# A change to a kernel

A Trainium2 kernel in Tile. Each change is traced through the code before it is run; then its result is given, and at the end why.

## The inputs

From the reference program:

~~~python
D_MODEL = 1024
BATCH = 1
SEQ = 512
DEPTH = 2
DEC_BATCH = 8
DEC_SEQ = 1
PAST_LEN = 2048
PAGE_SIZE = 128
N_A_LAYERS = DEPTH // 2
N_B_LAYERS = DEPTH - N_A_LAYERS
EXPAND = 2
MIX_WIDTH = EXPAND * D_MODEL
HGRN_HEAD_DIM = 128
HGRN_HEADS = MIX_WIDTH // HGRN_HEAD_DIM
CHUNK = 16
HEAD_DIM = 64
N_Q_HEADS = MIX_WIDTH // HEAD_DIM
KV_HEADS = N_Q_HEADS // 8
Q_PER_KV = N_Q_HEADS // KV_HEADS
WINDOW = 128
ROT_DIM = HEAD_DIM // 4
ROPE_THETA = 500000.0
PLE_DIM = 256
EPS = 1e-6
ATTN_SCALE = HEAD_DIM ** -0.5
kernel_name = "yoco_hgrn2_swa_sink_step"
_drawn_inputs = setup_inputs
def setup_inputs(seed: int = 0) -> dict:
    key = jax.random.key(seed)
    ks = jax.random.split(key, 20)
    f32 = jnp.float32
    w_buf = min(WINDOW, PAST_LEN)
    def nrm(k, shape, scale=1.0):
        return jax.random.normal(k, shape, f32) * scale
    return {
        "x_prompt": nrm(ks[0], (BATCH, SEQ, D_MODEL)),
        "x_sample": nrm(ks[1], (DEC_BATCH, DEC_SEQ, D_MODEL)),
        "p_prompt": nrm(ks[2], (DEPTH, BATCH, SEQ, PLE_DIM)),
        "p_sample": nrm(ks[3], (DEPTH, DEC_BATCH, DEC_SEQ, PLE_DIM)),
        "state_hgrn": nrm(ks[4], (N_A_LAYERS, DEC_BATCH, HGRN_HEADS, HGRN_HEAD_DIM, HGRN_HEAD_DIM), 0.5),
        "cache_k": nrm(ks[5], (DEC_BATCH, w_buf, KV_HEADS, HEAD_DIM)),
        "cache_v": nrm(ks[6], (DEC_BATCH, w_buf, KV_HEADS, HEAD_DIM)),
        "pre_norm_g": 1.0 + nrm(ks[7], (DEPTH, D_MODEL), 0.02),
        "post_norm_g": 1.0 + nrm(ks[8], (DEPTH, D_MODEL), 0.02),
        "w_in_a": nrm(ks[9], (N_A_LAYERS, D_MODEL, 4 * MIX_WIDTH), D_MODEL ** -0.5),
        "lb_logits": nrm(ks[10], (N_A_LAYERS + 1, MIX_WIDTH)),
        "onorm_a": 1.0 + nrm(ks[11], (N_A_LAYERS, MIX_WIDTH), 0.02),
        "w_out_a": nrm(ks[12], (N_A_LAYERS, MIX_WIDTH, D_MODEL), MIX_WIDTH ** -0.5),
        "kv_norm_g": 1.0 + nrm(ks[13], (D_MODEL,), 0.02),
        "w_kv": nrm(ks[14], (D_MODEL, 2 * KV_HEADS * HEAD_DIM), D_MODEL ** -0.5),
        "w_in_b": nrm(ks[15], (N_B_LAYERS, D_MODEL, 2 * MIX_WIDTH), D_MODEL ** -0.5),
        "sinks": nrm(ks[16], (N_B_LAYERS, N_Q_HEADS), 0.5),
        "w_out_b": nrm(ks[17], (N_B_LAYERS, MIX_WIDTH, D_MODEL), MIX_WIDTH ** -0.5),
        "w_pe": nrm(ks[18], (DEPTH, PLE_DIM, D_MODEL), PLE_DIM ** -0.5),
        "w_pg": nrm(ks[19], (DEPTH, D_MODEL, D_MODEL), D_MODEL ** -0.5),
    }
def setup_inputs(seed=0):
    import zlib
    import numpy as np
    out = dict(_drawn_inputs(seed))
    spreads = {}
    factors = {'post_norm_g': 2.779, 'onorm_a': 3.311, 'kv_norm_g': 2.742, 'sinks': 6.779}
    for name, (base, spread) in spreads.items():
        noise = np.random.default_rng([zlib.crc32(name.encode()), seed]).standard_normal(out[name].shape)
        drawn = base * np.exp(spread * noise) if base else spread * noise
        out[name] = __import__('jax').numpy.asarray(drawn.astype(out[name].dtype))
    for name, factor in factors.items():
        out[name] = (out[name] * factor).astype(out[name].dtype)
    return out
~~~

## The kernel

This version passes the check below. Parts that the changes do not touch are left out, as marked.

~~~python
from contextlib import ExitStack
import numpy as np
import concourse.bass as bass
import concourse.tile as tile
from concourse import mybir
from concourse._compat import with_exitstack
F32 = mybir.dt.float32
F32R = mybir.dt.float32r
I32 = mybir.dt.int32
AF = mybir.ActivationFunctionType
ALU = mybir.AluOpType
AX = mybir.AxisListType
PSUM = bass.MemoryType.PSUM
DRAM = bass.MemoryType.DRAM
P = 128
D_MODEL = 1024
KC = D_MODEL // P
SEQ = 512
NB = 8
T = SEQ + NB
TH = T // 2
NCH = SEQ // P
HEADS = 16
KVH = 4
HD = 64
EPS = 1e-6
SCALE = HD ** -0.5
NEG = -1.0e30
SWAP = list(range(8, 16)) + list(range(0, 8)) + list(range(16, 32))
PRE0, PRE1, POST0, POST1, KVG, ONORM, LB0, LB1 = 0, 8, 16, 24, 32, 40, 56, 72
class Tile128:
    def __init__(self, src, kc, xs, evac, before=None):
        self.src, self.kc, self.xs, self.evac, self.before = src, kc, xs, evac, before
class Step:
    def __init__(self, tc, ins, outs, pools):
        self.tc, self.nc = tc, tc.nc
        self.i, self.o = ins, outs
        self.cp, self.wp, self.ap, self.pj, self.ph, self.dp = pools
        self.sp = None
        self.Kh = None
        self.sides = []
        self.n = 0
    def name(self, s):
        self.n += 1
        return f"{s}_{self.n}"
    def act(self, tag, bufs, dtype=F32, cols=T):
        return self.ap.tile([P, cols], dtype, name=self.name(tag), tag=tag, bufs=bufs)
    def x_(self, dtype=F32):
        return self.act("x", 8, dtype)
    def xr_(self, dtype=F32, cols=T):
        return self.act("xr", 8, dtype, cols)
    def g_(self, dtype=F32, cols=T):
        return self.act("g", 16, dtype, cols)
    def xs_(self, dtype=F32R):
        return self.act("xs", 16, dtype)
    def og_(self):
        return self.act("og", 12, F32R)
    def tmp_(self, dtype=F32, cols=T):
        return self.act("tmp", 3, dtype, cols)
    def small(self, tag, shape, bufs=2, dtype=F32):
        return self.sp.tile(shape, dtype, name=self.name(tag), tag=tag, bufs=bufs)
    def bank(self):
        return self.ph.tile([P, 512], F32, name=self.name("ph"), tag="ph")
    def pair(self):
        return self.pj.tile([P, 2, 512], F32, name=self.name("pj"), tag="pj")
    def consts(self):
        nc, cp, i = self.nc, self.cp, self.i
        self.vec = cp.tile([P, 88], F32, name="vec")
        nc.sync.dma_start(self.vec, i["vec"])
        self.ident = cp.tile([P, P], F32, name="ident")
        nc.sync.dma_start(self.ident, i["ident"])
        self.ones = cp.tile([P, 1], F32, name="ones")
        nc.vector.memset(self.ones, 1.0)
        self.mhalf = cp.tile([P, 8], F32, name="mhalf")
        nc.gpsimd.memset(self.mhalf, -0.5)
    def more_consts(self):
        nc, cp, i = self.nc, self.cp, self.i
        self.lmask = cp.tile([P, 7, 64], I32, name="lmask")
        nc.sync.dma_start(self.lmask.rearrange("p a b -> p (a b)"), i["lmask"])
        self.amask = cp.tile([P, 256], F32, name="amask")
        nc.sync.dma_start(self.amask, i["amask"])
        self.sinkb = cp.tile([P, 32], F32, name="sinkb")
        nc.sync.dma_start(self.sinkb, i["sinkb"])
        self.sinks = cp.tile([64, KVH], F32, name="sinks")
        nc.sync.dma_start(self.sinks, i["sinks"])
    def lower_bounds(self):
        nc, cp, v = self.nc, self.cp, self.vec
        l0, l1 = v[:, LB0 : LB0 + 16], v[:, LB1 : LB1 + 16]
        m = cp.tile([P, 16], F32, name="lbm")
        nc.vector.tensor_tensor(m, l0, l1, op=ALU.max)
        d = cp.tile([P, 32], F32, name="lbd")
        nc.vector.tensor_tensor(d[:, :16], l0, m, op=ALU.subtract)
        nc.vector.tensor_tensor(d[:, 16:], l1, m, op=ALU.subtract)
        e = cp.tile([P, 32], F32, name="lbe")
        nc.scalar.activation(e, d, AF.Exp)
        s = cp.tile([P, 16], F32, name="lbs")
        nc.vector.tensor_tensor(s, e[:, :16], e[:, 16:], op=ALU.add)
        nc.vector.reciprocal(s, s)
        self.lb = cp.tile([P, 16], F32, name="lb")
        nc.vector.tensor_tensor(self.lb, e[:, :16], s, op=ALU.mult)
        self.omlb = cp.tile([P, 16], F32, name="omlb")
        nc.vector.tensor_scalar(self.omlb, self.lb, -1.0, 1.0, op0=ALU.mult, op1=ALU.add)
    def launch(self, gen, lag=1):
        self.sides.append([lag, gen])
    def tick(self):
        for s in list(self.sides):
            s[0] -= 1
            if s[0] <= 0:
                lag = next(s[1], None)
                if lag is None:
                    self.sides.remove(s)
                else:
                    s[0] = lag
    def stream(self, tiles):
        loaded, ready = {}, {}
        n = len(tiles)
        def load(i):
            if i < n and i not in loaded:
                t = tiles[i]
                raw = self.wp.tile([P, KC * P], F32, name=self.name("wr"), tag="wr", bufs=3)
                self.nc.sync.dma_start(raw[:, : t.kc * P], t.src)
                loaded[i] = raw
        def halves(i):
            if i < n and i not in ready:
                load(i)
                ready[i] = self.halves(loaded[i], tiles[i].kc)
        for i, t in enumerate(tiles):
            halves(i)
            load(i + 1)
            load(i + 2)
            if t.before:
                while not t.before():
                    assert self.sides
                    self.tick()
            ps = self.pair()
            w = ready.pop(i)
            for k in range(t.kc):
                while len(t.xs) <= k:
                    assert self.sides
                    self.tick()
                self.mm(ps, w, k, t.xs[k], k == 0, k == t.kc - 1)
                if k == min(2, t.kc - 1):
                    halves(i + 1)
                if k < t.kc - 1:
                    self.tick()
            t.evac(ps)
            self.tick()
        while self.sides:
            self.tick()
    def halves(self, raw, kc):
        nc, wp = self.nc, self.wp
        n = kc * P
        hi = wp.tile([P, KC * P], F32R, name=self.name("wh"), tag="wh", bufs=2)
        nc.scalar.copy(hi[:, :n], raw[:, :n])
        lo = wp.tile([P, KC * P], F32R, name=self.name("wl"), tag="wl", bufs=2)
        nc.vector.tensor_tensor(lo[:, :n], raw[:, :n], hi[:, :n].bitcast(F32), op=ALU.subtract)
        return hi, lo
    def mm(self, ps, w, k, x, start, stop):
        nc = self.nc
        hi, lo = w
        xh, xl = x
        sl = slice(k * P, (k + 1) * P)
        seq = ((hi, xh), (lo, xh), (hi, xl))
        for n, (a, b) in enumerate(seq):
            for h in range(2):
                nc.tensor.matmul(
                    ps[:, h, :TH],
                    a[:, sl],
                    b[:, h * TH : (h + 1) * TH],
                    start=start and n == 0,
                    stop=stop and n == 2,
                )
    @staticmethod
    def flat(ps):
        return ps[:, :, :TH]
    @staticmethod
    def two(t):
        return t.rearrange("p (a b) -> p a b", a=2)
    def split(self, x, tag):
        nc = self.nc
        hi, lo = tag(F32R), tag(F32R)
        nc.scalar.copy(hi, x)
        nc.vector.tensor_tensor(lo, x, hi.bitcast(F32), op=ALU.subtract)
        return hi, lo
    def square_into(self, acc, x, first):
        nc = self.nc
        if first:
            nc.scalar.activation(acc, x, AF.Square)
            return
        sq = self.tmp_()
        nc.scalar.activation(sq, x, AF.Square)
        nc.vector.tensor_tensor(acc, acc, sq, op=ALU.add)
    def rsqrt_small(self, ps, rows, cols, n, tag):
        nc = self.nc
        ms = self.small(tag + "m", [P, 8])
        nc.vector.tensor_scalar(ms[:rows, :cols], ps, 1.0 / n, EPS, op0=ALU.mult, op1=ALU.add)
        r = self.small(tag + "r", [P, 8])
        nc.gpsimd.tensor_tensor(r[:rows, :cols], ms[:rows, :cols], self.mhalf[:rows, :cols], op=ALU.pow)
        return r
    def rstd(self, acc):
        nc = self.nc
        ps = self.bank()
# ... lines 203 to 215 left out
        R = self.act("R", 1)
        nc.scalar.copy(R[:, :SEQ], pb)
        nc.scalar.copy(R[:, SEQ:], p8[:, :NB])
        return R
    def embed_parts(self, layer):
        nc = self.nc
        out = []
        for k in range(2):
            t = self.g_()
            nc.sync.dma_start(t, self.i["pT"][layer, k])
            out.append(self.split(t, self.g_))
        return out
    def embed(self, layer, store):
        nc = self.nc
        xs = []
        def before():
            if not xs:
                xs.extend(self.embed_parts(layer))
            return True
        def evac(m):
            def f(ps):
                t = self.tmp_()
                nc.scalar.copy(self.two(t), self.flat(ps))
                nc.sync.dma_start(store[m], t)
            return f
        return [Tile128(self.i["w_pe"][layer, m], 2, xs, evac(m), before) for m in range(KC)]
    def residual(self, layer, mix, acc, res, hs, xs):
        nc = self.nc
        post = POST0 if layer == 0 else POST1
        R = yield from self.rstd(acc())
        for c in range(KC):
            h = res[c]
            t = self.tmp_()
            nc.vector.scalar_tensor_tensor(
                t, mix[c], self.vec[:, post + c : post + c + 1], R, op0=ALU.mult, op1=ALU.mult
            )
            nc.gpsimd.tensor_tensor(h, h, t, op=ALU.add)
            xs.append(self.split(h, self.xs_))
            hs.append(h)
            yield 1
    def gates(self, layer, hs, xs, store, finish):
        nc = self.nc
        def evac(m):
            def f(ps):
                pe = self.tmp_()
                nc.sync.dma_start(pe, store[m])
                s = self.tmp_()
                nc.scalar.activation(self.two(s), self.flat(ps), AF.Sigmoid)
                nc.vector.tensor_tensor(s, s, pe, op=ALU.mult)
                nc.vector.tensor_tensor(hs[m], hs[m], s, op=ALU.add)
                finish(m, hs[m])
            return f
        return [Tile128(self.i["w_pg"][layer, m], KC, xs, evac(m)) for m in range(KC)]
    def out_tiles(self, src, parts, before, mix, first, last, after):
        nc = self.nc
        xs = []
        def start():
            if not xs and before():
                xs.extend(parts())
            return bool(xs)
        def evac(m):
            def f(ps):
                if first:
                    mix[m] = self.x_()
                    nc.scalar.copy(self.two(mix[m]), self.flat(ps))
                else:
                    nc.vector.tensor_tensor(self.two(mix[m]), self.two(mix[m]), self.flat(ps), op=ALU.add)
                if last:
                    if m == 0:
                        self.acc = self.act("acc", 1)
                    self.square_into(self.acc, mix[m], m == 0)
                    if m == KC - 1:
                        after()
            return f
        n = src(0).shape[-1] // P
        return [Tile128(src(m), n, xs, evac(m), start) for m in range(KC)]
    def proj_a(self, h, xs, st, done):
        nc = self.nc
        def silu(key):
            def evac(ps):
                s = self.tmp_()
                nc.scalar.activation(self.two(s), self.flat(ps), AF.Sigmoid)
                st[key] = self.g_()
                nc.vector.tensor_tensor(self.two(st[key]), self.two(s), self.flat(ps), op=ALU.mult)
            return evac
        def forget(ps):
            s = self.tmp_()
            nc.scalar.activation(self.two(s), self.flat(ps), AF.Sigmoid)
            st["f"] = self.g_()
            nc.vector.tensor_scalar(
                st["f"], s, self.omlb[:, h : h + 1], self.lb[:, h : h + 1], op0=ALU.mult, op1=ALU.add
            )
            st["k"] = self.g_()
            nc.vector.tensor_scalar(st["k"], st["f"], -1.0, 1.0, op0=ALU.mult, op1=ALU.add)
        def value(ps):
            st["v"] = self.g_()
            nc.scalar.copy(self.two(st["v"]), self.flat(ps))
        gate = silu("z")
        def last(ps):
            gate(ps)
            done()
        evs = (silu("q"), forget, value, last)
        return [Tile128(self.i["w_in_a"][n * HEADS + h], KC, xs, ev) for n, ev in enumerate(evs)]
    def transposes(self, src, dst):
        nc = self.nc
        ps = self.bank()
        for c in range(NCH):
            nc.tensor.transpose(ps[:, c * P : (c + 1) * P], src[:, c * P : (c + 1) * P], self.ident)
        nc.scalar.copy(dst, ps)
    def sample_a(self, h, st, osg, slot):
        nc = self.nc
        d = self.dp.tile([3, P, NB], F32, name=self.name("sd"), tag="sd", bufs=3)
        for n, key in enumerate(("f", "k", "q")):
            nc.sync.dma_start(d[n], st[key][:, SEQ:])
        big = lambda: self.small("sb", [P, P, NB], 5)
        S = big()
        nc.sync.dma_start(S.rearrange("p a b -> p (a b)"), self.i["state"][h])
        fb, kb, qb = big(), big(), big()
        for n, t in enumerate((fb, kb, qb)):
            nc.sync.dma_start(
                t.rearrange("p a b -> p (a b)"),
                d[n].rearrange("a b -> (a b)").unsqueeze(0).to_broadcast([P, P * NB]),
            )
        yield 8
        v = st["v"][:, SEQ:].unsqueeze(1).to_broadcast([P, P, NB])
        nc.gpsimd.tensor_tensor(S, S, fb, op=ALU.mult)
        nc.gpsimd.tensor_tensor(kb, kb, v, op=ALU.mult)
        nc.gpsimd.tensor_tensor(S, S, kb, op=ALU.add)
        nc.sync.dma_start(self.o["st_s"][h], S.rearrange("p a b -> p (a b)"))
        nc.gpsimd.tensor_tensor(qb, S, qb, op=ALU.mult)
        yield 14
        nc.vector.tensor_reduce(osg[:, slot], qb.rearrange("p a b -> p b a"), AX.X, ALU.add)
        st["so"] = True
    def hgrn(self, h, st, osg, slot):
        nc = self.nc
        q, f, k, v = st["q"], st["f"], st["k"], st["v"]
        Tb = self.small("hT", [P, SEQ], 2)
        Tm, at, Ts = f[:, :SEQ], 0, []
        for lev in range(7):
            Ts.append(Tm.rearrange("p (b u) -> p b u", u=2))
            n2 = SEQ >> (lev + 1)
            Tm = Tb[:, at : at + n2]
            at += n2
            nc.gpsimd.tensor_tensor(Tm, Ts[-1][:, :, 0], Ts[-1][:, :, 1], op=ALU.mult)
        Q = self.xr_(cols=SEQ)
# ... lines 361 to 365 left out
        AT = self.xr_(cols=SEQ)
        ps = self.bank()
# ... lines 368 to 432 left out
        S = self.small("hS", [P, SEQ], 1)
# ... lines 434 to 456 left out
        on = self.tmp_(cols=SEQ)
# ... lines 458 to 471 left out
        hi, lo = (self.og_(), self.og_()) if h < 14 else (self.xs_(), self.xs_())
# ... lines 473 to 477 left out
        st["zs"] = zs
    def sample_norm(self, sts, osg):
        nc = self.nc
        n = len(sts) * NB
        o = osg.rearrange("p a b -> p (a b)")[:, :n]
        sq = self.small("nq", [P, 32])
        nc.scalar.activation(sq[:, :n], o, AF.Square)
        ps = self.bank()
        nc.tensor.matmul(ps[:n, 0:1], sq[:, :n], self.ones, start=True, stop=True)
        r = self.rsqrt_small(ps[:n, 0:1], n, 1, P, "nn")
        yield 4
        pb = self.bank()
        nc.tensor.matmul(pb[:, :n], r[:n, 0:1].to_broadcast([n, P]), self.ident[:n, :n], start=True, stop=True)
        u = self.small("nu", [P, 32])
        nc.vector.tensor_tensor(u[:, :n], o, pb[:, :n], op=ALU.mult)
        for a, st in enumerate(sts):
            w = u[:, a * NB : (a + 1) * NB]
            hi, lo = st["og"]
            nc.vector.tensor_tensor(w, w, st["zs"], op=ALU.mult)
            nc.scalar.copy(hi[:, SEQ:], w)
            nc.vector.tensor_tensor(lo[:, SEQ:], w, hi[:, SEQ:].bitcast(F32), op=ALU.subtract)
            st["done"] = True
    def rope(self, ps, C, S, out):
        nc = self.nc
        a = self.tmp_()
        nc.vector.tensor_tensor(self.two(a), self.flat(ps), self.two(C), op=ALU.mult)
        b = self.tmp_()
        nc.vector.stream_shuffle(self.two(b), self.flat(ps), mask=SWAP)
        nc.gpsimd.tensor_tensor(b, b, S, op=ALU.mult)
        nc.vector.tensor_tensor(out, a, b, op=ALU.add)
    def keys_values(self, kvx):
        nc = self.nc
        self.ks = [self.cp.tile([P, NB], F32, name=f"ks{n}") for n in range(2)]
        self.vs = self.cp.tile([NB, KVH * HD], F32, name="vs")
        def first():
            if not self.Kh:
                self.Kh = [self.xr_(F32R, SEQ) for n in range(KVH)]
                self.Kl = [self.xr_(F32R, SEQ) for n in range(KVH)]
        def key(j):
            def evac(ps):
                k = self.x_()
                self.rope(ps, self.CR, self.SR, k)
                first()
                nc.sync.dma_start(self.o["ck"][j], k[:, SEQ - P : SEQ])
                nc.sync.dma_start(self.o["ck_s"][j], k[:, SEQ:])
                nc.scalar.copy(self.ks[j], k[:, SEQ:])
                hi, lo = self.split(k, self.x_)
                for a in range(2):
                    n = 2 * j + a
                    src = slice(a * HD, (a + 1) * HD)
                    for b in range(2):
                        dst = slice(b * HD, (b + 1) * HD)
                        nc.scalar.copy(self.Kh[n][dst], hi[src, :SEQ].bitcast(F32))
                        nc.vector.tensor_copy(self.Kl[n][dst], lo[src, :SEQ].bitcast(F32))
            return evac
        def value(j):
            def evac(ps):
                v = self.x_()
                nc.vector.tensor_tensor(self.two(v), self.flat(ps), self.two(self.R), op=ALU.mult)
                if j == 0:
                    self.V = [self.small(f"V{n}", [P, KVH, 2 * HD], 1, F32R) for n in range(NCH)]
                pt = self.bank()
                for c in range(NCH):
                    nc.tensor.transpose(pt[:, c * P : (c + 1) * P], v[:, c * P : (c + 1) * P], self.ident)
                for c in range(NCH):
                    vt = pt[:, c * P : (c + 1) * P].rearrange("p (n d) -> p n d", n=2)
                    V = self.V[c][:, 2 * j : 2 * j + 2]
                    nc.scalar.copy(V[:, :, :HD], vt)
                    nc.vector.tensor_tensor(V[:, :, HD:], vt, V[:, :, :HD].bitcast(F32), op=ALU.subtract)
                    if c == NCH - 1:
                        vo = self.small("vo", [P, P], 1)
                        nc.scalar.copy(vo, pt[:, c * P : (c + 1) * P])
                        nc.sync.dma_start(self.o["cv"][:, j * P : (j + 1) * P], vo)
                p8 = self.bank()
                nc.tensor.transpose(p8[:NB, :P], v[:, SEQ:], self.ident)
                nc.scalar.copy(self.vs[:, j * P : (j + 1) * P], p8[:NB, :P])
                if j == 1:
                    nc.sync.dma_start(self.o["cv_s"], self.vs)
            return evac
        evs = (key(0), key(1), value(0), value(1))
        return [Tile128(self.i["w_kv"][n], KC, kvx, ev) for n, ev in enumerate(evs)]
    def unit_proj(self, u, xs, st, queried, done):
        nc = self.nc
        kvh = u // 2
        rows = slice((kvh % 2) * HD, (kvh % 2 + 1) * HD)
        st["Q"], st["z"], st["og"] = [], [], []
        def query(c):
            def evac(ps):
                q = self.tmp_()
                self.rope(ps, self.C, self.S, q)
                for a in range(2):
                    s = self.g_(F32R)
                    me = slice(a * HD, (a + 1) * HD)
                    other = slice((1 - a) * HD, (2 - a) * HD)
                    nc.scalar.copy(s[me, :SEQ], q[me, :SEQ])
                    nc.vector.tensor_tensor(
                        s[other, :SEQ], q[me, :SEQ], s[me, :SEQ].bitcast(F32), op=ALU.subtract
                    )
                    st["Q"].append(s)
                    g = (u % 2) * 4 + 2 * c + a
                    nc.scalar.copy(st["qs"][rows, :, g], q[me, SEQ:])
                if c == 1:
                    queried()
            return evac
        def gate(c):
            def evac(ps):
                t = self.tmp_()
                nc.scalar.activation(self.two(t), self.flat(ps), AF.Tanh, scale=0.5)
                z = self.g_()
                nc.vector.scalar_tensor_tensor(
                    self.two(z), self.two(t), 1.0, self.flat(ps), op0=ALU.add, op1=ALU.mult
                )
                st["z"].append(z)
                if c == 1:
                    done()
            return evac
        def before():
            if not st["Q"]:
                if u % 2 == 0:
                    self.qs = self.small("qs", [P, NB, 8], 2)
                st["qs"] = self.qs
            return True
        w = self.i["w_in_b"]
        return [Tile128(w[2 * u + c], KC, xs, query(c), before) for c in range(2)] + [
            Tile128(w[16 + 2 * u + c], KC, xs, gate(c)) for c in range(2)
        ]
    def og_b(self, u, st):
        if not st["og"]:
            new = self.og_ if u < 7 else self.xs_
            st["og"].extend((new(), new()) for c in range(2))
        return st["og"]
    def unit_attn(self, u, st):
        osb = self.small("ao", [P, 2, SEQ], 2)
        for n in range(NCH):
            self.launch(self.block(u, st, n, osb))
            yield 11
    def block(self, u, st, n, osb):
        nc = self.nc
        kvh = u // 2
        keys = P if n == 0 else 2 * P
        k0 = 0 if n == 0 else (n - 1) * P
        mask = self.amask[:, P:] if n == 0 else self.amask
        W = self.small("aw", [P, 4, 2 * P], 2)
        rm = self.small("am", [P, 4])
# ... lines 622 to 647 left out
        den = self.small("ad", [P, 4])
        for j in range(4):
            nc.scalar.activation(
# ... lines 651 to 654 left out
                scale=SCALE,
                accum_out=den[:, j : j + 1],
            )
        nc.scalar.activation(es, es, AF.Exp)
        yield 4
        nc.vector.tensor_tensor(den, den, es, op=ALU.add)
        nc.vector.reciprocal(den, den)
        for j in range(4):
            nc.vector.tensor_scalar(W[:, j, :keys], W[:, j, :keys], den[:, j : j + 1], None, op0=ALU.mult)
        yield 3
        parts = []
        for kc in range(keys // P):
            pt = self.bank()
            for pos, j in enumerate((0, 2, 1, 3)):
                nc.tensor.transpose(pt[:, pos * P : (pos + 1) * P], W[:, j, kc * P : (kc + 1) * P], self.ident)
            hi = self.g_(F32R, SEQ)
            nc.scalar.copy(hi, pt)
            lo = self.g_(F32R, SEQ)
            nc.vector.tensor_tensor(lo, pt, hi.bitcast(F32), op=ALU.subtract)
            parts += [(kc, hi), (kc, lo)]
            yield 2
        yield 2
        po = self.bank()
        for x, (kc, pp) in enumerate(parts):
            V = self.V[k0 // P + kc][:, kvh]
# ... lines 680 to 694 left out
        for c, (hi, lo) in enumerate(self.og_b(u, st)):
# ... lines 696 to 709 left out
        vc = self.small("vc", [P, NB, HD], 1)
        nc.sync.dma_start(vc.rearrange("p a b -> p (a b)")[1:], self.i["vC"][kvh, 1:])
        nc.sync.dma_start(vc[0:1].rearrange("p a b -> p (a b)"), self.vs[:, kvh * HD : (kvh + 1) * HD])
        ps = self.bank()
# ... lines 714 to 729 left out
        den = self.small("bd", [64, 1])
        nc.scalar.activation(w, p2[:64, :P], AF.Exp, bias=rm, scale=SCALE, accum_out=den)
        nc.vector.tensor_tensor(den, den, es, op=ALU.add)
        nc.vector.reciprocal(den, den)
        nc.vector.tensor_scalar(w, w, den, None, op0=ALU.mult)
# ... lines 735 to 759 left out
    def pre_norm(self, xs, gain, out):
        nc = self.nc
        acc = self.act("acc", 1)
        for c in range(KC):
            self.square_into(acc, xs[c], c == 0)
            if c % 2:
                yield 1
        R = yield from self.rstd(acc)
        for c in range(KC):
            u = self.tmp_()
            nc.vector.scalar_tensor_tensor(
                u, xs[c], self.vec[:, gain + c : gain + c + 1], R, op0=ALU.mult, op1=ALU.mult
            )
            out.append(self.split(u, self.xs_))
            yield 1
    def kv_norm(self, res, out):
        nc = self.nc
        R = self.R = yield from self.rstd(self.acc1)
        self.CR, self.SR = self.x_(), self.x_()
        nc.vector.tensor_tensor(self.CR, self.C, R, op=ALU.mult)
        nc.gpsimd.tensor_tensor(self.SR, self.S, R, op=ALU.mult)
        yield 1
        for c in range(KC):
            u = self.tmp_()
            nc.vector.scalar_tensor_tensor(
                u, res[c], self.vec[:, PRE1 + c : PRE1 + c + 1], R, op0=ALU.mult, op1=ALU.mult
            )
            out.append(self.split(u, self.xs_))
            yield 3
    def run(self):
        nc, i, o = self.nc, self.i, self.o
        pe = [self.dp.tile([KC, P, T], F32, name=f"pe{n}") for n in range(2)]
        hd = self.dp.tile([KC, P, T], F32, name="hd")
        spA = self.tc.tile_pool(name="spA", bufs=1)
        self.sp = spA.__enter__()
        self.consts()
        tiles = []
        xn, h1, h1x, kvx, qx, h3, h3x = [], [], [], [], [], [], []
        e0, e1 = self.embed(0, pe[0]), self.embed(1, pe[1])
        x0 = []
        begin = e0[0].before
        def first():
            if not x0:
                begin()
                for c in range(KC):
                    t = self.x_()
                    nc.sync.dma_start(t, i["xT"][c])
                    x0.append(t)
                self.launch(self.pre_norm(x0, PRE0, xn))
                self.lower_bounds()
                self.more_consts()
            return True
        e0[0].before = first
        tiles += e0
        sts = [{} for _ in range(HEADS)]
        mix, mix1 = [None] * KC, [None] * KC
        osgs = {}
        groups = {6: (0, 1, 2, 3), 10: (4, 5, 6, 7), 16: (8, 9, 10, 11), 17: (12, 13), 18: (14,), 19: (15,)}
        member = {h: (g, n) for g, hs in groups.items() for n, h in enumerate(hs)}
        res = []
        def tail0():
            for c in range(KC):
                t = self.xr_()
                nc.sync.dma_start(t, i["xT"][c])
                res.append(t)
            self.launch(self.residual(0, mix, lambda: self.acc, res, h1, h1x))
        def out_a(g):
            hs = groups[g]
            def before():
                mine = [sts[h] for h in hs]
                if all("og" in s and "so" in s for s in mine) and "norm" not in mine[0]:
                    mine[0]["norm"] = True
                    self.launch(self.sample_norm(mine, osgs[g]))
                return all("done" in s for s in mine)
            a = (hs[0] % 4) * P
            src = lambda m: i["w_out_a"][hs[0] // 4, m, :, a : a + len(hs) * P]
            parts = lambda: [sts[h]["og"] for h in hs]
            return self.out_tiles(src, parts, before, mix, g == 6, g == 19, tail0)
        def done_a(h):
            def f():
                g, n = member[h]
                if n == 0:
                    osgs[g] = self.small("os", [P, 4, NB], 3)
                self.launch(self.hgrn(h, sts[h], osgs[g], n))
            return f
        for h in range(HEADS):
            tiles += self.proj_a(h, xn, sts[h], done_a(h))
            if h + 1 in groups:
                tiles += out_a(h + 1)
        for g in (17, 18, 19):
            tiles += out_a(g)
        tiles += e1
        def finish0(m, h):
            if m == 0:
                spA.__exit__(None, None, None)
                self.spB = self.tc.tile_pool(name="spB", bufs=1)
                self.sp = self.spB.__enter__()
                self.acc1 = self.act("acc", 1)
                self.C = self.cp.tile([P, T], F32, name="ropeC")
                nc.sync.dma_start(self.C, i["ropeC"])
                self.S = self.cp.tile([P, T], F32, name="ropeS")
                nc.sync.dma_start(self.S, i["ropeS"])
            g = self.vec[:, KVG + m : KVG + m + 1]
            hi, lo = self.g_(F32R), self.g_(F32R)
            nc.scalar.activation(hi, h, AF.Copy, scale=g)
            nc.vector.scalar_tensor_tensor(lo, h, g, hi.bitcast(F32), op0=ALU.mult, op1=ALU.subtract)
            kvx.append((hi, lo))
            self.square_into(self.acc1, h, m == 0)
            nc.sync.dma_start(hd[m], h)
            if m == KC - 1:
                self.launch(self.kv_norm(h1, qx))
        tiles += self.gates(0, h1, h1x, pe[0], finish0)
        tiles += self.keys_values(kvx)
        us = [{} for _ in range(8)]
        ogroups = {4: (0, 1), 6: (2, 3), 8: (4, 5), 9: (6,), 10: (7,)}
        res1 = []
        def tail1():
            for c in range(KC):
                t = self.g_()
                nc.sync.dma_start(t, hd[c])
                res1.append(t)
            self.launch(self.residual(1, mix1, lambda: self.acc, res1, h3, h3x))
        def out_b(g):
            mine = ogroups[g]
            a = (mine[0] % 2) * 2 * P
            src = lambda m: i["w_out_b"][mine[0] // 2, m, :, a : a + len(mine) * 2 * P]
            before = lambda: all("attn" in us[u] and "sample" in us[u] for u in mine)
            parts = lambda: [p for u in mine for p in us[u]["og"]]
            return self.out_tiles(src, parts, before, mix1, g == 4, g == 10, tail1)
        for u in range(8):
            queried = lambda u=u: self.launch(self.sample_b(u // 2, us[u - 1 : u + 1])) if u % 2 else None
            done = lambda u=u: self.launch(self.unit_attn(u, us[u]))
            tiles += self.unit_proj(u, qx, us[u], queried, done)
            if u + 1 in ogroups:
                tiles += out_b(u + 1)
        tiles += out_b(9) + out_b(10)
        def finish1(m, h):
            nc.sync.dma_start(o["yT"][m], h)
        tiles += self.gates(1, h3, h3x, pe[1], finish1)
        self.stream(tiles)
        self.spB.__exit__(None, None, None)
@with_exitstack
def tile_step(ctx: ExitStack, tc: tile.TileContext, ins: dict, outs: dict):
    cp = ctx.enter_context(tc.tile_pool(name="cp", bufs=1))
    wp = ctx.enter_context(tc.tile_pool(name="wp", bufs=2))
    ap = ctx.enter_context(tc.tile_pool(name="ap", bufs=1))
    dp = ctx.enter_context(tc.tile_pool(name="dp", bufs=1, space=DRAM))
    pj = ctx.enter_context(tc.tile_pool(name="pj", bufs=2, space=PSUM))
    ph = ctx.enter_context(tc.tile_pool(name="ph", bufs=4, space=PSUM))
    Step(tc, ins, outs, (cp, wp, ap, pj, ph, dp)).run()
def constants():
# ... lines 911 to 923 left out
    C = np.ones((HD, T), f)
    S = np.zeros((HD, T), f)
# ... lines 926 to 928 left out
    return {
# ... lines 930 to 932 left out
        "ropeC": np.concatenate([C, C], 0),
        "ropeS": np.concatenate([S, S], 0),
    }
def tiles(w, kc):
    K, M = w.shape[-2:]
    r = w.reshape(w.shape[:-2] + (K // (kc * P), kc, P, M // P, P))
    n = r.ndim
    lead = tuple(range(n - 5))
    r = r.transpose(lead + (n - 5, n - 2, n - 3, n - 4, n - 1))
    return r.reshape(r.shape[:-2] + (kc * P,))
def lay(inp):
    cols = lambda v: v.reshape(-1, P).T
    x = np.concatenate([inp["x_prompt"][0], inp["x_sample"][:, 0]], 0)
    p = np.concatenate([inp["p_prompt"][:, 0], inp["p_sample"][:, :, 0]], 1)
    ck, cv = inp["cache_k"], inp["cache_v"]
    sk = inp["sinks"][0]
    a = {
        "xT": x.T.reshape(KC, P, T),
        "pT": p.transpose(0, 2, 1).reshape(2, 2, P, T),
        "w_in_a": tiles(inp["w_in_a"][0], KC)[0],
        "w_out_a": tiles(inp["w_out_a"][0], 4),
        "w_kv": tiles(inp["w_kv"], KC)[0],
        "w_in_b": tiles(inp["w_in_b"][0], KC)[0],
        "w_out_b": tiles(inp["w_out_b"][0], 4),
        "w_pe": tiles(inp["w_pe"], 2)[:, 0],
        "w_pg": tiles(inp["w_pg"], KC)[:, 0],
        "vec": np.concatenate(
            [
                cols(inp["pre_norm_g"][0]),
                cols(inp["pre_norm_g"][1]),
                cols(inp["post_norm_g"][0]),
                cols(inp["post_norm_g"][1]),
                cols(inp["kv_norm_g"]),
                cols(inp["onorm_a"][0]),
                cols(inp["lb_logits"][0]),
                cols(inp["lb_logits"][1]),
            ],
            1,
        ),
        "state": inp["state_hgrn"][0].transpose(1, 3, 2, 0).reshape(HEADS, P, P * NB),
        "kT": ck.transpose(2, 3, 0, 1).reshape(2, P, NB * P),
        "vC": cv.transpose(2, 1, 0, 3).reshape(KVH, P, NB * HD),
        "sinkb": np.broadcast_to(sk[None, :], (P, 32)),
        "sinks": np.broadcast_to(sk.reshape(KVH, 8).T[None], (NB, 8, KVH)).reshape(64, KVH),
    }
    a.update(constants())
    return {k: np.ascontiguousarray(v) for k, v in a.items()}
OUTS = {
# ... lines 981 to 988 left out
def kernel(**inputs):
# ... lines 990 to 993 left out
    ins = {
        k: nc.dram_tensor(f"in_{k}", v.shape, mybir.dt.from_np(v.dtype), kind="ExternalInput").ap()
        for k, v in arrays.items()
    }
    outs = {k: nc.dram_tensor(f"out_{k}", s, F32, kind="ExternalOutput").ap() for k, s in OUTS.items()}
# ... lines 999 to 1010 left out
    return tuple(np.ascontiguousarray(t) for t in outs)
~~~

## The check

Each version is built for the chip and then run in the instruction-level simulator with its race detector on. The run must end, and the outputs must be finite and agree with the reference within bounds. A version can fail by a data race, a semaphore race, a deadlock, NaN or inf, wrong values, a read of memory that it has not written, or a refusal by the build. The simulator fills memory that was never written with NaN and refuses most reads of bytes that still belong to an earlier tile. Tile gives a tile its slot at its first write; tiles of one tag take their slots in the order in which the code first writes them, while other ready work may be reordered; a deadlock over slots is found when the kernel is built.

## Change 1, to the kernel above

~~~diff
--- before.py
+++ after.py
@@ -28,9 +28,11 @@
 NEG = -1.0e30
 SWAP = list(range(8, 16)) + list(range(0, 8)) + list(range(16, 32))
 PRE0, PRE1, POST0, POST1, KVG, ONORM, LB0, LB1 = 0, 8, 16, 24, 32, 40, 56, 72
+GROUPS_A = {6: (0, 1, 2, 3), 10: (4, 5, 6, 7), 16: (8, 9, 10, 11), 17: (12, 13), 18: (14,), 19: (15,)}
+GROUPS_B = {4: (0, 1), 6: (2, 3), 8: (4, 5), 9: (6,), 10: (7,)}
 class Tile128:
-    def __init__(self, src, kc, xs, evac, before=None):
-        self.src, self.kc, self.xs, self.evac, self.before = src, kc, xs, evac, before
+    def __init__(self, src, k0, kc, xs, evac, before=None):
+        self.src, self.k0, self.kc, self.xs, self.evac, self.before = src, k0, kc, xs, evac, before
 class Step:
     def __init__(self, tc, ins, outs, pools):
         self.tc, self.nc = tc, tc.nc
@@ -56,7 +58,7 @@
     def og_(self):
         return self.act("og", 12, F32R)
     def tmp_(self, dtype=F32, cols=T):
-        return self.act("tmp", 3, dtype, cols)
+        return self.act("tmp", 4, dtype, cols)
     def small(self, tag, shape, bufs=2, dtype=F32):
         return self.sp.tile(shape, dtype, name=self.name(tag), tag=tag, bufs=bufs)
     def bank(self):
@@ -112,48 +114,47 @@
                 else:
                     s[0] = lag
     def stream(self, tiles):
+        loads = [n for n, t in enumerate(tiles) if t.k0 == 0]
         loaded, ready = {}, {}
-        n = len(tiles)
-        def load(i):
-            if i < n and i not in loaded:
-                t = tiles[i]
-                raw = self.wp.tile([P, KC * P], F32, name=self.name("wr"), tag="wr", bufs=3)
-                self.nc.sync.dma_start(raw[:, : t.kc * P], t.src)
-                loaded[i] = raw
-        def halves(i):
-            if i < n and i not in ready:
-                load(i)
-                ready[i] = self.halves(loaded[i], tiles[i].kc)
-        for i, t in enumerate(tiles):
-            halves(i)
-            load(i + 1)
-            load(i + 2)
+        def load(n):
+            if n < len(loads) and n not in loaded:
+                loaded[n] = self.wp.tile([P, KC * P], F32, name=self.name("wr"), tag="wr", bufs=3)
+                self.nc.sync.dma_start(loaded[n], tiles[loads[n]].src)
+        def halves(n):
+            if n < len(loads) and n not in ready:
+                load(n)
+                ready[n] = self.halves(loaded[n], n)
+        n = -1
+        for t in tiles:
+            if t.k0 == 0:
+                n += 1
+                halves(n)
+                load(n + 1)
+                load(n + 2)
             if t.before:
                 while not t.before():
                     assert self.sides
                     self.tick()
             ps = self.pair()
-            w = ready.pop(i)
             for k in range(t.kc):
                 while len(t.xs) <= k:
                     assert self.sides
                     self.tick()
-                self.mm(ps, w, k, t.xs[k], k == 0, k == t.kc - 1)
-                if k == min(2, t.kc - 1):
-                    halves(i + 1)
+                self.mm(ps, ready[n], t.k0 + k, t.xs[k], k == 0, k == t.kc - 1)
+                if t.k0 + k == 1:
+                    halves(n + 1)
                 if k < t.kc - 1:
                     self.tick()
             t.evac(ps)
             self.tick()
         while self.sides:
             self.tick()
-    def halves(self, raw, kc):
+    def halves(self, raw, n):
         nc, wp = self.nc, self.wp
-        n = kc * P
         hi = wp.tile([P, KC * P], F32R, name=self.name("wh"), tag="wh", bufs=2)
-        nc.scalar.copy(hi[:, :n], raw[:, :n])
+        nc.scalar.copy(hi, raw)
         lo = wp.tile([P, KC * P], F32R, name=self.name("wl"), tag="wl", bufs=2)
-        nc.vector.tensor_tensor(lo[:, :n], raw[:, :n], hi[:, :n].bitcast(F32), op=ALU.subtract)
+        nc.vector.tensor_tensor(lo, raw, hi.bitcast(F32), op=ALU.subtract)
         return hi, lo
     def mm(self, ps, w, k, x, start, stop):
         nc = self.nc
@@ -238,7 +239,7 @@
                 nc.scalar.copy(self.two(t), self.flat(ps))
                 nc.sync.dma_start(store[m], t)
             return f
-        return [Tile128(self.i["w_pe"][layer, m], 2, xs, evac(m), before) for m in range(KC)]
+        return [Tile128(self.i["w_pe"][layer, m // 4], m % 4 * 2, 2, xs, evac(m), before) for m in range(KC)]
     def residual(self, layer, mix, acc, res, hs, xs):
         nc = self.nc
         post = POST0 if layer == 0 else POST1
@@ -265,8 +266,8 @@
                 nc.vector.tensor_tensor(hs[m], hs[m], s, op=ALU.add)
                 finish(m, hs[m])
             return f
-        return [Tile128(self.i["w_pg"][layer, m], KC, xs, evac(m)) for m in range(KC)]
-    def out_tiles(self, src, parts, before, mix, first, last, after):
+        return [Tile128(self.i["w_pg"][layer, m], 0, KC, xs, evac(m)) for m in range(KC)]
+    def out_tiles(self, src, n, parts, before, mix, first, last, after):
         nc = self.nc
         xs = []
         def start():
@@ -287,8 +288,7 @@
                     if m == KC - 1:
                         after()
             return f
-        n = src(0).shape[-1] // P
-        return [Tile128(src(m), n, xs, evac(m), start) for m in range(KC)]
+        return [Tile128(src[m * n // KC], m * n % KC, n, xs, evac(m), start) for m in range(KC)]
     def proj_a(self, h, xs, st, done):
         nc = self.nc
         def silu(key):
@@ -315,7 +315,7 @@
             gate(ps)
             done()
         evs = (silu("q"), forget, value, last)
-        return [Tile128(self.i["w_in_a"][n * HEADS + h], KC, xs, ev) for n, ev in enumerate(evs)]
+        return [Tile128(self.i["w_in_a"][n * HEADS + h], 0, KC, xs, ev) for n, ev in enumerate(evs)]
     def transposes(self, src, dst):
         nc = self.nc
         ps = self.bank()
@@ -336,14 +336,14 @@
                 t.rearrange("p a b -> p (a b)"),
                 d[n].rearrange("a b -> (a b)").unsqueeze(0).to_broadcast([P, P * NB]),
             )
-        yield 8
+        yield 10
         v = st["v"][:, SEQ:].unsqueeze(1).to_broadcast([P, P, NB])
         nc.gpsimd.tensor_tensor(S, S, fb, op=ALU.mult)
         nc.gpsimd.tensor_tensor(kb, kb, v, op=ALU.mult)
         nc.gpsimd.tensor_tensor(S, S, kb, op=ALU.add)
         nc.sync.dma_start(self.o["st_s"][h], S.rearrange("p a b -> p (a b)"))
         nc.gpsimd.tensor_tensor(qb, S, qb, op=ALU.mult)
-        yield 14
+        yield 26
         nc.vector.tensor_reduce(osg[:, slot], qb.rearrange("p a b -> p b a"), AX.X, ALU.add)
         st["so"] = True
     def hgrn(self, h, st, osg, slot):
@@ -555,7 +555,7 @@
                     nc.sync.dma_start(self.o["cv_s"], self.vs)
             return evac
         evs = (key(0), key(1), value(0), value(1))
-        return [Tile128(self.i["w_kv"][n], KC, kvx, ev) for n, ev in enumerate(evs)]
+        return [Tile128(self.i["w_kv"][n], 0, KC, kvx, ev) for n, ev in enumerate(evs)]
     def unit_proj(self, u, xs, st, queried, done):
         nc = self.nc
         kvh = u // 2
@@ -598,8 +598,8 @@
                 st["qs"] = self.qs
             return True
         w = self.i["w_in_b"]
-        return [Tile128(w[2 * u + c], KC, xs, query(c), before) for c in range(2)] + [
-            Tile128(w[16 + 2 * u + c], KC, xs, gate(c)) for c in range(2)
+        return [Tile128(w[2 * u + c], 0, KC, xs, query(c), before) for c in range(2)] + [
+            Tile128(w[16 + 2 * u + c], 0, KC, xs, gate(c)) for c in range(2)
         ]
     def og_b(self, u, st):
         if not st["og"]:
@@ -659,9 +659,10 @@
         yield 4
         nc.vector.tensor_tensor(den, den, es, op=ALU.add)
         nc.vector.reciprocal(den, den)
-        for j in range(4):
-            nc.vector.tensor_scalar(W[:, j, :keys], W[:, j, :keys], den[:, j : j + 1], None, op0=ALU.mult)
-        yield 3
+        nc.gpsimd.tensor_tensor(
+            W[:, :, :keys], W[:, :, :keys], den.unsqueeze(2).to_broadcast([P, 4, keys]), op=ALU.mult
+        )
+        yield 6
         parts = []
         for kc in range(keys // P):
             pt = self.bank()
@@ -792,7 +793,6 @@
         hd = self.dp.tile([KC, P, T], F32, name="hd")
         spA = self.tc.tile_pool(name="spA", bufs=1)
         self.sp = spA.__enter__()
-        self.consts()
         tiles = []
         xn, h1, h1x, kvx, qx, h3, h3x = [], [], [], [], [], [], []
         e0, e1 = self.embed(0, pe[0]), self.embed(1, pe[1])
@@ -805,6 +805,7 @@
                     t = self.x_()
                     nc.sync.dma_start(t, i["xT"][c])
                     x0.append(t)
+                self.consts()
                 self.launch(self.pre_norm(x0, PRE0, xn))
                 self.lower_bounds()
                 self.more_consts()
@@ -814,7 +815,7 @@
         sts = [{} for _ in range(HEADS)]
         mix, mix1 = [None] * KC, [None] * KC
         osgs = {}
-        groups = {6: (0, 1, 2, 3), 10: (4, 5, 6, 7), 16: (8, 9, 10, 11), 17: (12, 13), 18: (14,), 19: (15,)}
+        groups = GROUPS_A
         member = {h: (g, n) for g, hs in groups.items() for n, h in enumerate(hs)}
         res = []
         def tail0():
@@ -831,10 +832,9 @@
                     mine[0]["norm"] = True
                     self.launch(self.sample_norm(mine, osgs[g]))
                 return all("done" in s for s in mine)
-            a = (hs[0] % 4) * P
-            src = lambda m: i["w_out_a"][hs[0] // 4, m, :, a : a + len(hs) * P]
+            src = i["w_out_a"][hs[0] : hs[0] + len(hs)]
             parts = lambda: [sts[h]["og"] for h in hs]
-            return self.out_tiles(src, parts, before, mix, g == 6, g == 19, tail0)
+            return self.out_tiles(src, len(hs), parts, before, mix, g == 6, g == 19, tail0)
         def done_a(h):
             def f():
                 g, n = member[h]
@@ -848,7 +848,7 @@
                 tiles += out_a(h + 1)
         for g in (17, 18, 19):
             tiles += out_a(g)
-        tiles += e1
+        tiles += e1[:4]
         def finish0(m, h):
             if m == 0:
                 spA.__exit__(None, None, None)
@@ -871,7 +871,7 @@
         tiles += self.gates(0, h1, h1x, pe[0], finish0)
         tiles += self.keys_values(kvx)
         us = [{} for _ in range(8)]
-        ogroups = {4: (0, 1), 6: (2, 3), 8: (4, 5), 9: (6,), 10: (7,)}
+        ogroups = GROUPS_B
         res1 = []
         def tail1():
             for c in range(KC):
@@ -881,18 +881,17 @@
             self.launch(self.residual(1, mix1, lambda: self.acc, res1, h3, h3x))
         def out_b(g):
             mine = ogroups[g]
-            a = (mine[0] % 2) * 2 * P
-            src = lambda m: i["w_out_b"][mine[0] // 2, m, :, a : a + len(mine) * 2 * P]
+            src = i["w_out_b"][2 * mine[0] : 2 * (mine[0] + len(mine))]
             before = lambda: all("attn" in us[u] and "sample" in us[u] for u in mine)
             parts = lambda: [p for u in mine for p in us[u]["og"]]
-            return self.out_tiles(src, parts, before, mix1, g == 4, g == 10, tail1)
+            return self.out_tiles(src, 2 * len(mine), parts, before, mix1, g == 4, g == 10, tail1)
         for u in range(8):
             queried = lambda u=u: self.launch(self.sample_b(u // 2, us[u - 1 : u + 1])) if u % 2 else None
             done = lambda u=u: self.launch(self.unit_attn(u, us[u]))
             tiles += self.unit_proj(u, qx, us[u], queried, done)
             if u + 1 in ogroups:
                 tiles += out_b(u + 1)
-        tiles += out_b(9) + out_b(10)
+        tiles += out_b(9) + out_b(10) + e1[4:]
         def finish1(m, h):
             nc.sync.dma_start(o["yT"][m], h)
         tiles += self.gates(1, h3, h3x, pe[1], finish1)
@@ -940,6 +939,13 @@
     lead = tuple(range(n - 5))
     r = r.transpose(lead + (n - 5, n - 2, n - 3, n - 4, n - 1))
     return r.reshape(r.shape[:-2] + (kc * P,))
+def grouped(w, sizes):
+    out, k = [], 0
+    for n in sizes:
+        t = tiles(w[k * P : (k + n) * P], n)[0]
+        out.append(t.reshape(n, KC // n, P, n * P).transpose(0, 2, 1, 3).reshape(n, P, KC * P))
+        k += n
+    return np.concatenate(out, 0)
 def lay(inp):
     cols = lambda v: v.reshape(-1, P).T
     x = np.concatenate([inp["x_prompt"][0], inp["x_sample"][:, 0]], 0)
@@ -950,11 +956,11 @@
         "xT": x.T.reshape(KC, P, T),
         "pT": p.transpose(0, 2, 1).reshape(2, 2, P, T),
         "w_in_a": tiles(inp["w_in_a"][0], KC)[0],
-        "w_out_a": tiles(inp["w_out_a"][0], 4),
+        "w_out_a": grouped(inp["w_out_a"][0], [len(g) for g in GROUPS_A.values()]),
         "w_kv": tiles(inp["w_kv"], KC)[0],
         "w_in_b": tiles(inp["w_in_b"][0], KC)[0],
-        "w_out_b": tiles(inp["w_out_b"][0], 4),
-        "w_pe": tiles(inp["w_pe"], 2)[:, 0],
+        "w_out_b": grouped(inp["w_out_b"][0], [2 * len(g) for g in GROUPS_B.values()]),
+        "w_pe": np.stack([grouped(w, [2]) for w in inp["w_pe"]]),
         "w_pg": tiles(inp["w_pg"], KC)[:, 0],
         "vec": np.concatenate(
             [
~~~

### Trace

**Step 1: the hunks in order.**
- `GROUPS_A`, `GROUPS_B`: the two group dicts move to module level, with values unchanged.
- `Tile128` gains `k0`, a chunk offset inside one 8-chunk weight tile.
- Tag `tmp` goes from 3 to 4 slots, 2080 more bytes per partition.
- `stream`: weight loads are counted by `n`, with a new one only where `k0 == 0`. `halves` works on the full 1024 columns.
- `embed`, `gates`, `out_tiles`, `proj_a`, `keys_values`, `unit_proj` pass `k0`; `out_tiles` indexes `src[m * n // KC]`.
- `sample_a`: yields go 8 to 10 and 14 to 26.
- `block`: four vector multiplies become one gpsimd multiply on `W` with broadcast `den`; yield 3 becomes 6.
- `consts()` moves behind the `xT` loads.
- `e1` is split into `e1[:4]` at the old place and `e1[4:]` after `out_b(10)`.
- Host: `grouped` lays out `w_out_a`, `w_out_b` and `w_pe`.

**Step 2: host layout against `k0`.** For n=4, `tiles(...)[0]` is (8,128,512). `reshape(4, 2, 128, 512)`, transposed and flattened, gives (4,128,1024), so m sits in tile m//2 at column (m%2)*512. The kernel takes `m*4//8` = m//2 and `m*4%8` = 4(m%2) chunks, which is the same place. For n=2, m=5 gives tile 1, k0=2; the host puts it in tile 1 at column 256, which is chunk 2. For n=1, m=7 gives tile 0, chunk 7. Group A sizes are 4,4,4,2,1,1 = 16 rows and each group yields as many tiles as it has chunks, so `hs[0]` is the right start. Group B gives 4,4,4,2,2 = 16 with start `2 * mine[0]`. `w_pe` becomes (2,2,128,1024), indexed `[layer, m // 4]`. All of these agree.

**Step 3: the load loop.** The first trip has n=0: `halves(0)`, then loads 1 and 2, three `wr` slots. At `t.k0 + k == 1`, `halves(1)` takes the second `wh`/`wl` slot. For a kc=1 group, m=1 has k0=1 and k=0, so the trigger fires once per load. For kc=2, m=0 at k=1 fires it. When load n+1 is split, the tiles on load n-1 are already coded. At the last load, `halves(n+1)` and `load` are guarded by `len(loads)`. `halves` reads all 1024 raw columns, and each load writes all of them because every source is now P by 1024. Nothing unwritten is read.

**Step 4: `consts` moved.** Is anything read before it is written? `begin()` runs `embed_parts`, which uses only `pT`, `g_` and `split`. The `xT` loads need no constants. `pre_norm` is a generator whose body starts at a later `tick`, after `self.ones` and `self.vec` exist. `lower_bounds` follows `self.consts()`. The names exist in time.

**Step 5: `sample_a`.** Tag `sb` has 5 slots, and each head writes four tiles: S, fb, kb, qb. With the longer second yield, the next head may write its four while the earlier `qb` waits for its reduce. One held plus four new is five. Heads arrive about 32 projection ticks apart, against 36 ticks here, so two such `qb` tiles do not pile up ahead of a later head's four. The launch inside `hgrn` is left out, so this closes only as far as printed.

**Step 6: `block`.** The gpsimd operands `W` and `den` are SBUF tiles from `self.small`; nothing touches PSUM. The broadcast is [P,4,keys], matching `W[:, :, :keys]`. The reciprocal runs on the vector engine before gpsimd reads `den`, and that dependency is tracked on the tile. The arithmetic equals four per-column multiplies. The remaining lines that set the life of `aw` are partly left out.

**Step 7: space.** `tmp` adds 2080 bytes. `ap` is then 66 tiles of 2080 = 137280 and `wp` is 7 × 4096 = 28672. The printed `cp` and `spA` tiles bring about 203 KB (decimal) against about 212,800 bytes. Small tiles in the left-out lines prevent a full total.

**Step 8: the split of `e1`.** What do `e1[4:]` read? All eight tiles share one closure list `xs`. `before` fills it only `if not xs`, which happens at `e1[0]`. `embed_parts` does `out.append(self.split(t, self.g_))` for k=0 and 1, so four tiles of tag `g` (hi and lo, twice) are live. The raw `t` tiles are freed after the splits. The last readers of the four are now the matmuls of e1[7], which stand after `out_b(10)`. Nothing rebuilds them.

**Step 9: who needs `g` meanwhile?** `g` has 16 slots. `finish0` takes `hi, lo = self.g_(F32R), self.g_(F32R)` for m=0..7, 16 tiles, and `kvx` keeps them all. Each of the four `keys_values` tiles reads kvx[0] to kvx[7], so kvx[0] is last read in the `value(1)` tile. Before the change all of `e1` ended before `gates(0)`, so 16 slots were enough. Now 4 are pinned and 12 remain. m=0 to m=5 take 12. At m=6, the `AF.Copy` write of `hi` needs a 13th.

**Step 10: can a slot come free?** A kvx tile is released only after the `value(1)` matmuls. `key(0)` cannot finish its sum without kvx[6] and kvx[7], and its `pj` pair is held until its evacuation. With two `pj` slots, `value(0)` and `value(1)` get no pair. The other way out is running `e1[4:]` early. Their pairs and their `wr`, `wh` and `wl` tiles are first written in tag order, behind all of layer B, which itself depends on `kvx` and on later `g` tiles. So kvx[6] waits for e1[7] or `value(1)`, and both wait behind kvx[6]. The cycle is closed whichever free slot is picked.

**Step 11: weighing.** Layout, load counting, constants and the gpsimd multiply show no fault in the printed lines. Space is close but cannot be totalled. The `g` shortage holds on every schedule: 4 + 16 tiles must be live in 16 slots. The forecast is a deadlock over slots of tag `g`, found when the kernel is built.

Verdict before the run: it deadlocks (chance of passing: 3 in 100).

### Result

The version deadlocked.

~~~text
DeadlockException: Deadlock detected!
Tile vc_1626_10370 (needed by I-10371, InstDMACopy from kernel.py::712) is waiting for a slot of tag 'vc' of pool 'spB' (bufs=1); all of that tag's slots are held by vc_1418_9328.
Tile kc_1872_11690 (needed by I-11691, InstDMACopy from kernel.py::709) is waiting for a slot of tag 'kc' of pool 'spB' (bufs=1); all of that tag's slots are held by kc_1417_9325.
Tile g_1260_8391 (needed by I-8393, InstActivation from kernel.py::864) is waiting for a slot of tag 'g' of pool 'ap' (bufs=16); all of that tag's slots are held by g_1158_7765, g_1159_7766, g_1161_7771, g_1162_7772, g_1207_7979, g_1208_7980, g_1215_8046, g_1216_8047, g_1224_8115, g_1225_8116, g_1233_8184, g_1234_8185, g_1242_8253, g_1243_8254, g_1251_8322, g_1252_8323.
Tile wh_1305_8604 (needed by I-8605, InstTensorCopy from kernel.py::155) is waiting for a slot of tag 'wh' of pool 'wp' (bufs=2); all of that tag's slots are held by wh_1265_8414, wh_1277_8493.
Tile wr_1339_8776 (needed by I-8777, InstDMACopy from kernel.py::122) is waiting for a slot of tag 'wr' of pool 'wp' (bufs=3); all of that tag's slots are held by wr_1275_8478, wr_1303_8589, wr_1318_8678.
If the tiles on a line above must be live at the same time, raise bufs= for their tag or give some of them another tag.
  line 1005, in kernel: with tile.TileContext(nc) as tc:
~~~

## Trying a fix

Step 9 found it. `g_1260_8391`, wanted by the `AF.Copy` of `finish0` at m=6, is the 13th; the holders `g_1158_7765` to `g_1162_7772` are the four embedding parts, and the next twelve are m=0 to m=5. `e1[4:]` needs parts of its own.

~~~diff
--- before.py
+++ after.py
@@ -796,5 +796,6 @@
         tiles = []
         xn, h1, h1x, kvx, qx, h3, h3x = [], [], [], [], [], [], []
-        e0, e1 = self.embed(0, pe[0]), self.embed(1, pe[1])
+        e0 = self.embed(0, pe[0])
+        e1 = self.embed(1, pe[1])[:4] + self.embed(1, pe[1])[4:]
         x0 = []
         begin = e0[0].before
~~~

Each half of `e1` gets its own `xs`, so the first four parts end with `e1[3]` and `kvx` has all 16 slots. After `out_b(10)`, `res1` holds 8 and the rebuilt parts with their raw tiles take 6: 14 of 16. No space is added. The risk left is a second shortage in layer B, where `yield 6` prolongs each attention block across left-out lines; a pass is the likelier end. Chance of passing: 77 in 100.

The patched version passed the check.

The run confirms step 9's shortage and the cure: the whole change passes with the operands rebuilt, though the patched version was not run on a chip. The layer B shortage that the forecast feared did not show. Given up is the single load and split of layer 1's `pT`, now made twice. A separate `xs` per half inside `embed` would serve too. No hunk was tested alone.

## Why change 1 failed

The rule is in the code: a tile keeps its slot until its last use, here a read, and operands shared through one closure list are read by every tile of that list, here from tag `g` with 16 slots. Before the change `tiles += e1` stood ahead of `gates(0)`, so all eight readers ended before `finish0` took its pairs. The other lines of the message are likely work stuck behind this.

On a chip. The build stops while the instructions are being ordered, so no program exists and nothing reaches a chip.

The trace in hindsight. Steps 8 to 10 decided it and hold. Step 7's figures also recount (66 × 2080 = 137280, 7 × 4096 = 28672).

Step 5 rested partly on a guess about when heads launch, step 6 on left-out lines of `block`, and step 7 could not total the space. The patched version keeps the longer yields, the gpsimd multiply and the four `tmp` slots, and it passes the check, so none of these fails there. The trace named no second fault, and the run showed none.

To carry over. When a tile list is cut and part of it is moved later, check for operands shared through one closure: they stay live until the last moved reader. Add them to the slots that the work in between must hold at once in the same tag.
